# A change to a kernel

A Trainium2 kernel in raw Bass. Each change is traced through the code before it is run; then its result is given, and at the end why.

## The inputs

From the reference program:

~~~python
D_MODEL = 1024
BATCH = 1
SEQ = 256
DEPTH = 1
MEM_LEN = 256
HEAD_DIM = 64
N_HEADS = D_MODEL // HEAD_DIM
N_KV_GROUPS = 4
HEADS_PER_GROUP = N_HEADS // N_KV_GROUPS
CMP_BLOCK = 32
CMP_STRIDE = 16
SEL_BLOCK = 64
SEL_TOP_N = 16
WINDOW = 512
Q_BLOCK = 128
SEL_Q_CHUNK = 16
CONV_CH = D_MODEL
CONV_WIDTH = 31
X_HEADS = 4
X_HEAD_DIM = D_MODEL // X_HEADS
D_FF = int(math.ceil(8 * D_MODEL / 3 / 256)) * 256
REL_BUCKETS = 32
REL_MAX_DIST = 128
EPS = 1e-6
SPLIT_SIZES = (
    2 * CONV_CH,
    N_HEADS * HEAD_DIM,
    N_KV_GROUPS * HEAD_DIM,
    N_KV_GROUPS * HEAD_DIM,
    N_KV_GROUPS * HEAD_DIM,
    N_KV_GROUPS * HEAD_DIM,
    N_KV_GROUPS * HEAD_DIM,
    N_KV_GROUPS * HEAD_DIM,
    3 * N_HEADS,
    D_MODEL,
    D_MODEL,
)
N_IN = sum(SPLIT_SIZES)
SPLIT_POINTS = tuple(int(v) for v in np.cumsum(SPLIT_SIZES)[:-1])
D_MIX = D_MODEL
D_A = D_MIX // 2
D_B = D_MIX - D_A
A_GROUPS = 8
A_GROUP_DIM = D_A // A_GROUPS
CHUNK = 128
B_HEADS = 8
N_KEYS = 128
def setup_inputs(seed=0):
    out = dict(first_inputs(seed))
    for name, value in second_inputs(seed + 1).items():
        if name != "x":
            out[name + "_2"] = value
    return out
def setup_inputs(seed=0):
    import zlib
    import numpy as np
    out = dict(_drawn_inputs(seed))
    spreads = {}
    factors = {'norm_mix_g': 3.104,
     'conv_ln_g': 2.726,
     'norm_x_g': 6.649,
     'ln_v_g_2': 10.55,
     'ln_v_b_2': 9.861,
     'b_spatial_2': 10.412,
     'out_norm_a_g_2': 10.774,
     'out_norm_b_g_2': 10.305,
     'norm2_g_2': 9.936,
     'final_norm_g_2': 8.178,
     'conv_dw_b': 3.234,
     'conv_ln_b': 4.726,
     'norm_ffn_g': 4.305}
    for name, (base, spread) in spreads.items():
        noise = np.random.default_rng([zlib.crc32(name.encode()), seed]).standard_normal(out[name].shape)
        drawn = base * np.exp(spread * noise) if base else spread * noise
        out[name] = __import__('jax').numpy.asarray(drawn.astype(out[name].dtype))
    for name, factor in factors.items():
        out[name] = (out[name] * factor).astype(out[name].dtype)
    return out
~~~

## The kernel

This version passes the check below. Parts that the changes do not touch are left out, as marked.

~~~python
from contextlib import ExitStack
import math
import numpy as np
import concourse.bass as bass
from concourse import mybir
F32 = mybir.dt.float32
F32R = mybir.dt.float32r
BF16 = mybir.dt.bfloat16
U32 = mybir.dt.uint32
ALU = mybir.AluOpType
ACT = mybir.ActivationFunctionType
AX = mybir.AxisListType.X
P = 128
S = 256
TT = S // P
D = 1024
KC = D // P
RING = 4
# ... lines 19 to 22 left out
NH = G * R
CONV_W = 31
CMP_BLOCK, CMP_STRIDE = 32, 16
NCMP = (S - CMP_BLOCK) // CMP_STRIDE + 1
XH, XHD = 4, 256
FC = 22
H2, HD2 = 8, 64
PH, TOPK, NK = 8, 16, 128
# ... lines 31 to 36 stand in the diff
          ("ffn", 3 * FC), ("va", 4), ("q2", 4), ("k2", 4), ("ua", 4), ("v2", 4), ("wout2", 8),
          ("wq2", 2 * PH), ("expert_u", NEXP), ("expert_v", NEXP)]
FIRST, UNITS = {}, 0
PWOUT = [(0, 0), (0, 1), (0, 2), (1, 0), (0, 3), (1, 1), (0, 4), (1, 2), (0, 5), (1, 3), (0, 6), (1, 4), (0, 7), (1, 5), (1, 6), (1, 7)]
for _name, _n in STAGES:
    FIRST[_name] = UNITS
    UNITS += _n
(G_MIX, G_X, G_FFN, G_FINAL, G_NORM1, G_NORM2, CONV_B, CONV_LNG, CONV_LNB, G_OUT2, G_BOTH) = range(11)
def build(nc, stream, xT_d, memT_d, cols_d, dw_d, onehot_d, relb_d, pos_d, w1_d, w2_d, ident_d, iota_d,
          lnv_d, rope_d, wsT_d, bs_d, lc_d, skT_d, fg_d, out_d):
    ctx = ExitStack()
    with ctx:
        def sb(name, shape, dt=F32):
            return ctx.enter_context(nc.sbuf_tensor(name, shape, dt))
        def sem(name):
            return ctx.enter_context(nc.semaphore(name))
# ... lines 53 to 60 stand in the diff
        ident = sb("ident", [P, P])
        ones = sb("ones_mean", [P, P])
        std = sb("std", [P, S])
        act2 = sb("act_out", [P, 2, S])
        routeT = sb("routeT", [P, 3, S])
        hot = sb("onehots", [P, 2, TB, P])
        eps = sb("eps", [P, 1])
        spare = sb("spare", [P, 1])
        mx = sb("row_max", [P, 2, 6])
        sums = sb("row_sum", [P, 2, 6])
        rinv = sb("row_scale", [P, 2, 6])
        def at(offset, *dims):
            n = int(np.prod(dims))
            v = arena[:, offset:offset + n]
            if len(dims) == 2:
                v = v.rearrange("p (a b) -> p a b", a=dims[0])
            elif len(dims) == 3:
                v = v.rearrange("p (a b c) -> p a b c", a=dims[0], b=dims[1])
            elif len(dims) == 4:
                v = v.rearrange("p (a b c d) -> p a b c d", a=dims[0], b=dims[1], c=dims[2])
            return v
# ... lines 82 to 90 left out
        bias = at(17408, NH, 384)
# ... lines 92 to 143 left out
        cidx = at(26624, TT * PH, TOPK).bitcast(U32)
        cpart = at(26880, 2, TT * PH * TOPK).bitcast(U32)
        cpartb = at(27392, 256).bitcast(BF16).rearrange("p (t k a h) -> p t k a h", t=TT, k=2, a=TOPK)
        pick = at(27904, 3, TT, PH * TOPK)
        psm = at(28672, TT * PH)
        iota = at(28688, P)
        skT = at(28816, 2, P)
# ... lines 151 to 156 stand in the diff
        fsq = at(2048, TT, D)
        fg = hot[:].rearrange("p q t i -> p (q t i)")
        bank = [ctx.enter_context(nc.psum_tensor(f"bank{b}", [P, 512], F32)) for b in range(8)]
        bias_d = nc.dram_tensor("bias_rows", [NH, 512], F32, kind="Internal")
        landed = [sem(f"unit_landed{s}") for s in range(RING)]
        hi_ready = sem("hi_ready")
        first_half_hi, first_half_lo = sem("first_half_hi"), sem("first_half_lo")
        lo_ready = sem("lo_ready")
        unit_done = sem("unit_done")
        bank_free = [sem(f"bank_free{b}") for b in range(8)]
# ... lines 167 to 233 left out
        wout2_bank = sem("wout2_bank")
        ffn_bank = sem("ffn_bank")
        sk_s = sem("sk_s")
        routed = sem("routed")
        route_t = sem("route_t")
        c_exp = sem("c_exp")
# ... lines 240 to 247 stand in the diff
        fin_bank, fin_sq = sem("fin_bank"), sem("fin_sq")
        fin_out = sem("fin_out")
        fg_in = sem("fg_in")
        stored = sem("stored")
        U = FIRST
        (O_MEM, O_MIX, O_XV, O_CONV, O_Y, O_X, O_XO, O_FFN, O_2, O_MIX2, O_PEER, O_EXP) = range(12)
# ... lines 254 to 260 left out
        uses, filled, base = [0] * 8, {}, {}
# ... lines 262 to 268 left out
        def _(sp):
            def load(u, slot, guarded):
                if guarded:
                    sp.wait_ge(lo_ready, u - RING + 1)
                src = stream[u] if isinstance(u, int) else stream[bass.ds(u, 1)].rearrange("a p n -> p (a n)")
                sp.dma_start(raw[:, slot, :], src).then_inc(landed[slot], 16)
            for half in range(2):
                c = slice(half * KC // 2, (half + 1) * KC // 2)
# ... lines 277 to 286 left out
            for t in range(TT):
                for half in range(2):
                    n0 = slice(half * 512, (half + 1) * 512)
# ... lines 290 to 293 left out
        def _(pe):
            def take(b, name=None):
                if uses[b]:
                    pe.wait_ge(bank_free[b], uses[b])
                uses[b] += 1
                if name is not None:
                    filled[name] = (b, uses[b])
            def drained(*banks):
                for b in banks:
                    pe.wait_ge(bank_free[b], uses[b])
            def unit(u):
                pe.wait_ge(lo_ready, u + 1)
            def three(out, wh, wl, xh, xl, start, stop, **kw):
# ... lines 307 to 312 stand in the diff
                unit(u)
                take(b, name)
                for c in range(KC):
                    m = pe.matmul(bank[b][:, 0:S], whole[u // 2 % 2][:, c * P:(c + 1) * P], hf[:, c, :], start=c == 0, stop=c == KC - 1)
                m.then_inc(unit_done, 1)
            def project_cols(u, b, name=None, first=None, last=False):
# ... lines 319 to 324 left out
                for c in range(KC):
                    c0 = slice(c * P, (c + 1) * P)
# ... lines 327 to 330 left out
                    m = three(bank[b][:, 0:S], w_hi[:, s, c0], w_lo[:, s, c0], a_hi[:, c, :], a_lo[:, c, :],
                              c == 0, c == KC - 1)
                    if last and c < KC - 1:
                        m.then_inc(opnd_used, 1)
                m.then_inc(unit_done, 1)
            def chunk_of(u, b, c):
                c0 = slice(c * P, (c + 1) * P)
                m = three(bank[b][:, 0:S], w_hi[:, u % RING, c0], w_lo[:, u % RING, c0], a_hi[:, c, :], a_lo[:, c, :],
                          c == 0, c == KC - 1)
                if c == KC - 1:
                    m.then_inc(unit_done, 1)
# ... lines 342 to 355 left out
            def row_unit(u0, j, b, first=None):
# ... lines 357 to 369 left out
                m.then_inc(unit_done, 1)
# ... lines 371 to 465 left out
            def nsa_values(pair):
# ... lines 467 to 472 left out
                for b in range(2):
                    for kt in range(2):
                        for hh in both:
# ... lines 476 to 478 left out
                            pe.matmul(o[r, kt * P:S], vrows[:, kt, v0], pT[:, hh % 2, b, n], start=b == 0 and kt == 0, stop=False,
                                      skip_group_check=True)
                for hh in both:
                    c, r, g, gp = head(hh)
                    pe.matmul(o[r, 0:S], vcmp[0:NCMP, gp, r], pT[0:NCMP, hh % 2, :, 384:512], start=False, stop=True,
                              skip_group_check=True).then_inc(attended, 1)
# ... lines 485 to 502 left out
            def gate_half(n, half):
# ... lines 504 to 507 left out
                for c in range(half * KC // 2, (half + 1) * KC // 2):
                    c0 = slice(c * P, (c + 1) * P)
# ... lines 510 to 512 left out
                if half:
                    m.then_inc(unit_done, 1)
# ... lines 515 to 542 left out
            def rows_out(u, n, xh, xl, name, landed_bank):
# ... lines 544 to 547 left out
                for c in range(KC):
                    c0 = slice(c * P, (c + 1) * P)
# ... lines 550 to 553 left out
                m.then_inc(unit_done, 1)
# ... lines 555 to 624 left out
            def ffn_up(u, slot, b, free):
                pe.wait_ge(lo_ready, u + 1)
                if free is not None:
                    pe.wait_ge(bank_free[b], free)
                for c in range(KC):
                    c0 = slice(c * P, (c + 1) * P)
                    m = three(bank[b][:, 0:S], w_hi[:, slot, c0], w_lo[:, slot, c0], a_hi[:, c, :], a_lo[:, c, :],
                              c == 0, c == KC - 1)
                m.then_inc(unit_done, 1)
            def ffn_down(u, slot, f, par, first=False, last=False):
                pe.wait_ge(lo_ready, u + 1)
                pe.wait_ge(hid_ready, f + 1)
                for c in range(KC):
                    c0 = slice(c * P, (c + 1) * P)
# ... lines 639 to 642 left out
                m.then_inc(unit_done, 1)
# ... lines 644 to 802 left out
            def expert_up(u, slot, b, free, first=None):
                pe.wait_ge(lo_ready, u + 1)
                pe.wait_ge(bank_free[b], free)
                for c in range(KC):
                    c0 = slice(c * P, (c + 1) * P)
                    if first is not None:
                        chunk_ready(first, c)
                    m = three(bank[b][:, 0:S], w_hi[:, slot, c0], w_lo[:, slot, c0], a_hi[:, c, :], a_lo[:, c, :],
                              c == 0, c == KC - 1)
                m.then_inc(unit_done, 1)
            u0 = U["expert_u"]
            def early_four(i, first=None):
                for k in range(RING):
                    b = 4 + k % 2
                    expert_up(i * RING + (u0 + k), (u0 + k) % RING, b, i * 2 + (uses[b] + k // 2), first if k == 0 else None)
# ... lines 818 to 820 left out
            with pe.Fori(1, EARLY // RING - 1) as i:
# ... lines 822 to 827 left out
                m.then_inc(route_t, 1)
            early_four(EARLY // RING - 1)
            for b in (4, 5):
                uses[b] += EARLY // 2
            base["early"] = uses[4:6]
            base["blocks"] = uses[6:8]
# ... lines 834 to 849 stand in the diff
            def down_half(slot, par, t, half, last=False):
                t0 = slice(t * P, (t + 1) * P)
                n0 = slice(half * 512, (half + 1) * 512)
                o = bank[2 * t + half][:, :]
                pe.matmul(o, h_hi[:, par, t0], w_hi[:, slot, n0], start=False, stop=False, skip_group_check=True)
                pe.matmul(o, h_hi[:, par, t0], w_lo[:, slot, n0], start=False, stop=False, skip_group_check=True)
                return pe.matmul(o, h_lo[:, par, t0], w_hi[:, slot, n0], start=False, stop=last, skip_group_check=True)
            def expert_down(u, slot, n, par):
                pe.wait_ge(lo_ready, u + 1)
                pe.wait_ge(ehid_ready, n + 1)
                for t in range(TT):
                    for half in range(2):
                        m = down_half(slot, par, t, half)
                m.then_inc(unit_done, 1)
            def last_two(u, n):
                for t in range(TT):
                    for half in range(2):
                        for k in range(2):
                            if t == 0 and half == 0:
                                pe.wait_ge(lo_ready, u + k + 1)
                                pe.wait_ge(ehid_ready, n + k + 1)
                            m = down_half((u + k) % RING, (n + k) % 2, t, half, last=k == 1)
                        m.then_inc(fin_bank, 1)
            u0 = U["expert_v"]
            with pe.Fori(0, NEXP // RING - 1) as i:
                for k in range(RING):
                    expert_down(i * RING + (u0 + k), (u0 + k) % RING, i * RING + k, k % 2)
            for n in range(NEXP - RING, NEXP - 2):
                expert_down(u0 + n, (u0 + n) % RING, n, n % 2)
            last_two(u0 + NEXP - 2, NEXP - 2)
        @block.gpsimd
        def _(pool):
# ... lines 882 to 897 left out
            def bias_rows(pair):
                rows = bass.AP(bias_d, 2 * pair * 512 + 1, [[1, P], [512, 2], [1, 384]])
                pool.dma_start(bias[:, 2 * pair:2 * pair + 2, :], rows).then_inc(bias_in[pair % 2], 16)
# ... lines 901 to 916 left out
            for kv in range(2):
                pool.wait_ge(unit_done, U["uconv"] + 14 + 3 * kv)
                pool.dma_start(w1[:, kv, :, :].rearrange("p a b -> p (a b)"), w1_d[kv]).then_inc(w1_in, 16)
            for hh in range(NH):
# ... lines 921 to 937 left out
                for pair, after_head in enumerate((1, 3, 9)):
                    if hh == after_head:
                        pool.wait_ge(taps, 2 * (CONV_W - 1) * (pair + 1))
                        if pair == 0:
                            pool.tensor_tensor(csum, cacc[:, 0, :], cacc[:, 1, :], ALU.add).then_inc(csum_seq, 1)
                        else:
                            pool.wait_ge(csum_seq, 2 * pair - 1)
                            pool.tensor_tensor(csum, csum, cacc[:, 2 * pair, :], ALU.add).then_inc(csum_seq, 1)
                            pool.wait_ge(csum_seq, 2 * pair)
                            pool.tensor_tensor(csum, csum, cacc[:, 2 * pair + 1, :], ALU.add).then_inc(csum_seq, 1)
# ... lines 948 to 964 left out
            for n in range(BLOCKS):
                q = n % 2
                if n >= 2:
                    pool.wait_ge(wall_ps, n - 1)
                for j in range(TB):
                    token = slice(n * TB + j, n * TB + j + 1)
                    ins = pool.tensor_scalar(hot[:, q, j, :], iota_k[:], routeT[:, 1, token], None, ALU.is_equal)
                ins.then_inc(hot_built, 1)
            pool.wait_ge(wall_ps, BLOCKS)
            pool.dma_start(fg, fg_d.to_broadcast([P, D])).then_inc(fg_in, 16)
        @block.scalar
        def _(act):
            rounded, seq = [0], [0]
            def hi(u, slot):
                act.wait_ge(landed[slot], (u - slot) * (16 // RING) + 16)
                if not isinstance(u, int) or u >= RING:
                    act.wait_ge(unit_done, u - RING + 1)
                dst = whole[u // 2 % 2] if isinstance(u, int) and u in WHOLE else w_hi[:, slot, :]
                act.activation(dst, raw[:, slot, :], ACT.Copy).then_inc(hi_ready, 1)
# ... lines 984 to 991 left out
            def from_unit(u):
                hi_to(u + RING)
                act.wait_ge(unit_done, u + 1)
            def copy_cols(name, n, dst, scale=1.0, func=ACT.Copy):
                from_unit(U[name] + n)
                b, _ = filled[(name, n)]
                act.activation(dst, bank[b][:, 0:S], func, scale=scale).then_inc(bank_free[b], 1)
            def copy_rows(name, first, dst, scale=1.0, func=ACT.Copy):
                from_unit(first + 3)
                for t in range(TT):
                    b, _ = filled[(name, t)]
                    act.activation(dst[t], bank[b][:, :], func, scale=scale).then_inc(bank_free[b], 1)
            def norm(k, b=3):
                act.wait_ge(norm_sum, k + 1)
                act.activation(std[:], bank[b][:, 0:S], ACT.Sqrt, bias=eps[:, 0:1]).then_inc(bank_free[b], 1)
# ... lines 1007 to 1015 left out
            def operand(k, source, ready):
                hi_to(FIRST_USE[k] + RING - 2)
                for c in range(KC):
                    if c < KC - 1:
                        act.wait_ge(opnd_used, RELEASED[k] + c + 1)
                    else:
                        act.wait_ge(unit_done, FIRST_USE[k])
                    ready(c)
                    act.activation(a_hi[:, c, :], source(c), ACT.Copy).then_inc(opnd_hi, 1)
# ... lines 1025 to 1027 left out
            def row_std(v, n):
                act.wait_ge(stat_ready, n)
                act.activation(v, v, ACT.Sqrt, bias=eps[:, 0:1]).then_inc(stat_std, 1)
            for half in range(2):
                act.wait_ge(mem_in[half], 16)
                for c in range(half * KC // 2, (half + 1) * KC // 2):
                    act.activation(a_hi[:, c, :], hf[:, c, :], ACT.Copy).then_inc(opnd_hi, 1)
                if half == 0:
                    act.wait_ge(landed[0], 16)
                    act.activation(w_hi[:, 0, 0:D // 2], raw[:, 0, 0:D // 2], ACT.Copy).then_inc(first_half_hi, 1)
                    act.activation(w_hi[:, 0, D // 2:D], raw[:, 0, D // 2:D], ACT.Copy).then_inc(hi_ready, 1)
# ... lines 1039 to 1041 left out
            for j in range(8):
# ... lines 1043 to 1048 left out
                if j == 2:
                    act.wait_ge(brow_done, 1)
                    act.activation(brow[0:NH, S:2 * S], bank[2][0:NH, 0:S], ACT.Copy, scale=-1.0).then_inc(bank_free[2], 1)
# ... lines 1052 to 1119 left out
            def gate_copy(n, b=7):
                act.wait_ge(unit_done, U["gattn"] + n + 1)
                dst = gatt[:, n, :] if n < KC else gcon[:, n - KC, :]
                act.activation(dst, bank[b][:, 0:S], ACT.Copy).then_inc(bank_free[b], 1)
            def probs_out(hh):
# ... lines 1125 to 1128 left out
                for b in range(2):
                    act.activation(pT[:, s, b, :], bank[4 + b][:, :], ACT.Copy).then_inc(bank_free[4 + b], 1)
            def nsa_out(pair):
                act.wait_ge(attended, 2 * pair + 2)
                b, _ = filled[("o", pair)]
                act.activation(qT[:, pair, :], bank[b][:, 0:S], ACT.Copy).then_inc(bank_free[b], 1)
# ... lines 1135 to 1161 left out
            act.activation(std[:], bank[1][:, 0:S], ACT.Sqrt, bias=eps[:, 0:1]).then_inc(bank_free[1], 1)
            hi_to(U["xv"] + 3 + RING)
            for c in range(KC):
                act.wait_ge(conv_ln, c + 1)
                act.activation(sq[:, c, :], hf[:, c, :], ACT.Silu, bias=cols[:, CONV_LNB, c:c + 1]).then_inc(conv_act, 1)
            copy_rows("xv0", U["xv"], [vx[:, t, 0:512] for t in range(TT)])
            for j in range(4):
                if j < 3:
                    hi_to(U["xv"] + 4 + j + RING)
                act.wait_ge(unit_done, U["xv"] + 4 + j + 1)
                for c in (2 * j, 2 * j + 1):
                    act.wait_ge(conv_act, c + 1)
                    act.activation(a_hi[:, c, :], sq[:, c, :], ACT.Copy).then_inc(opnd_hi, 1)
            copy_rows("xv1", U["xv"] + 4, [vx[:, t, 512:1024] for t in range(TT)])
            for i, (kind, n) in enumerate(PWOUT):
                hi_to(U["pwout"] + i + RING)
                if kind == 1 and n + 2 < KC or i == 1 or i == 2:
                    k = n + 2 if kind == 1 else i - 1
                    act.wait_ge(y_ready, k + 1)
                    if k >= 2:
                        act.wait_ge(unit_done, pwout_unit(1, k - 2) + 1)
                    act.activation(h_hi[:, k % 2, :], hf[:, k, :], ACT.Copy).then_inc(opnd_hi, 1)
            def tail_operand(name, k, gain, released):
                act.wait_ge(unit_done, FIRST_USE[k] - 1)
                for c in range(KC):
                    emptied(act, (name, c // 2))
                    if c == released:
                        act.wait_ge(unit_done, FIRST_USE[k])
                    act.activation(a_hi[:, c, :], xT[:, c, :], ACT.Copy, scale=cols[:, gain, c:c + 1]).then_inc(opnd_hi, 1)
# ... lines 1191 to 1193 left out
            def x_exp(h):
# ... lines 1195 to 1198 left out
                for t in range(TT):
                    ins = act.activation(xprob[:, s, t * S:(t + 1) * S], bank[6][:, t * S:(t + 1) * S], ACT.Exp,
                                         bias=mx[:, s, t:t + 1], scale=-1.0, accum_out=sums[:, s, t:t + 1])
                ins.then_inc(bank_free[6], 1)
            def x_copy(h):
# ... lines 1204 to 1206 left out
                act.activation(xpT[:, h % 2, :], bank[7][:, :], ACT.Copy).then_inc(bank_free[7], 1)
            def x_hi(h):
                for k in range(2):
# ... lines 1210 to 1212 left out
                    act.activation(dst[:, c, :], bank[(4 if h else 2) + k][:, 0:S], ACT.Copy).then_inc(opnd_hi, 1)
# ... lines 1214 to 1244 left out
            def ffn_hi(par, f):
                act.wait_ge(ffn_prod, f + 1)
                act.activation(h_hi[:, par, :], act2[:, par, :], ACT.Copy).then_inc(hid_hi, 1)
# ... lines 1248 to 1275 left out
            act.activation(std[0:2, :], bank[b][0:2, 0:S], ACT.Copy).then_inc(bank_free[b], 1)
# ... lines 1277 to 1283 left out
            act.activation(std[:], bank[7][:, 0:S], ACT.Sqrt, bias=eps[:, 0:1], scale=float(D)).then_inc(bank_free[7], 1)
            act.wait_ge(col_std, 4)
            def copy_scaled(name, dst, col, func=ACT.Copy):
                from_unit(U[name] + 3)
                for t in range(TT):
                    b, _ = filled[(name, t)]
                    act.activation(dst[:, t, :], bank[b][:, :], func, scale=col[:, t:t + 1]).then_inc(bank_free[b], 1)
# ... lines 1291 to 1296 left out
            def rotated_copies(n):
                for half in range(2):
                    act.wait_ge(qk_t, 2 * n + half + 1)
                    act.activation(qk2T[:, n, 2 * half:2 * half + 2, :].rearrange("p a b -> p (a b)"), bank[6 + half][:, :],
                                   ACT.Copy).then_inc(bank_free[6 + half], 1)
# ... lines 1302 to 1311 left out
            def probs_copy(h):
                b = 6 + h % 2
                act.wait_ge(p2t, h + 1)
                act.activation(pT2[:, h, :], bank[b][:, :], ACT.Copy).then_inc(bank_free[b], 1)
            def mix_hi(half):
                for c in range(4):
                    k = 4 * half + c
                    act.wait_ge(mix_t, 2 * half + c // 2 + 1)
                    act.activation(a_hi[:, k, :], bank[6 + c // 2][:, (c % 2) * S:(c % 2 + 1) * S], ACT.Copy,
                                   scale=cols[:, G_OUT2, k:k + 1]).then_inc(opnd_hi, 1)
# ... lines 1322 to 1342 left out
            def subkey_copy(hp):
                act.wait_ge(sk_s, hp + 1)
                b, _ = filled[("sk", hp)]
                act.activation(sc[:, :, hp, :], bank[b][:, 0:S].rearrange("p (t k) -> p t k", t=TT), ACT.Copy)\
                   .then_inc(bank_free[b], 1)
            for j in range(2 * PH):
# ... lines 1349 to 1353 left out
                if j == 9:
                    act.wait_ge(col_sum, 2)
                    act.activation(rcol, bank[7][:, 0:S:P], ACT.Copy).then_inc(bank_free[7], 1)
# ... lines 1357 to 1360 left out
            def early_gelu(i, k):
                u = u0 + k
                act.wait_ge(unit_done, i * RING + (u + 1))
                tile = wall[:, bass.ds(i * RING + k, 1), :].rearrange("p a t -> p (a t)")
                act.activation(tile, bank[4 + k % 2][:, 0:S], ACT.Gelu_apprx_tanh).then_inc(bank_free[4 + k % 2], 1)
                if not (isinstance(i, int) and k == RING - 1):
                    hi(i * RING + (u + 4), (u + 4) % RING)
            hi(u0 + RING - 1, (u0 + RING - 1) % RING)
            with act.Fori(0, EARLY // RING - 5) as i:
                for k in range(RING):
                    early_gelu(i, k)
            act.wait_ge(c_sub, 1)
            for t in range(TT):
                act.activation(pick[:, 2, t, :], pick[:, 2, t, :], ACT.Exp, scale=rcol[:, t:t + 1]).then_inc(c_exp, 1)
            with act.Fori(EARLY // RING - 5, EARLY // RING - 1) as i:
                for k in range(RING):
# ... lines 1377 to 1404 stand in the diff
                act.wait_ge(unit_done, n + u0)
                hidden_hi(n + 1, (k + 1) % 2)
                hi(n + (u0 + 3), (u0 + k + 3) % RING)
            with act.Fori(0, BLOCKS // RING - 1) as i:
                for k in range(RING):
# ... lines 1410 to 1417 stand in the diff
                    down(i, k)
            for n in range(NEXP - RING, NEXP - 1):
                act.wait_ge(unit_done, u0 + n)
                hidden_hi(n + 1, (n + 1) % 2)
                hi_end = u0 + n + 3
                if hi_end < UNITS:
                    hi(hi_end, hi_end % RING)
# ... lines 1425 to 1431 left out
            def fin_std(t):
                act.wait_ge(stat_ready, TT + 3 + t)
                act.activation(rinv[:, 0, t:t + 1], rinv[:, 0, t:t + 1], ACT.Sqrt, bias=eps[:, 0:1], scale=1.0 / D).then_inc(stat_std, 1)
# ... lines 1435 to 1439 left out
        def _(dve):
            split_done, seq = [0], [0]
            def lo(u, slot):
                dve.wait_ge(hi_ready, u + 1)
                n = 1 if isinstance(u, int) and u in WHOLE else D
                dve.tensor_tensor(w_lo[:, slot, 0:n], raw[:, slot, 0:n], (raw if n == 1 else w_hi)[:, slot, 0:n].bitcast(F32), ALU.subtract)\
                   .then_inc(lo_ready, 1)
# ... lines 1447 to 1454 left out
            def from_unit(u):
                lo_to(u + RING)
                dve.wait_ge(unit_done, u + 1)
# ... lines 1458 to 1476 left out
            def residual(name):
                for j in range(KC):
                    from_unit(U[name] + j)
                    b, _ = filled[(name, j)]
                    dve.tensor_tensor(xT[:, j, :], bank[b][:, 0:S], xT[:, j, :], ALU.add).then_inc(bank_free[b], 1)
                for j in range(KC):
                    emptied(dve, (name, j))
            for half in range(2):
                for c in range(half * KC // 2, (half + 1) * KC // 2):
                    dve.wait_ge(opnd_hi, c + 1)
                    dve.tensor_tensor(a_lo[:, c, :], hf[:, c, :], a_hi[:, c, :].bitcast(F32), ALU.subtract).then_inc(opnd_ready, 1)
                if half == 0:
# ... lines 1489 to 1492 left out
                    dve.tensor_tensor(w_lo[:, 0, D // 2:D], raw[:, 0, D // 2:D], w_hi[:, 0, D // 2:D].bitcast(F32), ALU.subtract)\
                       .then_inc(lo_ready, 1)
# ... lines 1495 to 1511 left out
            def glu(j):
                dve.wait_ge(unit_done, U["uconv"] + 2 * j + 2)
# ... lines 1514 to 1614 left out
            dve.tensor_tensor(csum, csum, cacc[:, KC - 1, :], ALU.add).then_inc(csum_done, 1)
# ... lines 1616 to 1632 left out
            for j in range(4):
                if j < 3:
                    lo_to(U["xv"] + 4 + j + RING)
                for c in (2 * j, 2 * j + 1):
                    dve.wait_ge(opnd_hi, KC * O_CONV + c + 1)
                    dve.tensor_tensor(a_lo[:, c, :], sq[:, c, :], a_hi[:, c, :].bitcast(F32), ALU.subtract).then_inc(opnd_ready, 1)
            def mixed_chunk(j):
                lo_to(pwout_unit(0, j) + RING)
                dve.wait_ge(unit_done, pwout_unit(0, j) + 1)
                dve.wait_ge(gate_sig, 2)
                b, _ = filled[("pw", j)]
                dve.tensor_tensor(cacc[:, j, :], bank[b][:, 0:S], gcon[:, j, :], ALU.mult).then_inc(bank_free[b], 1)
                emptied(dve, ("pw", j))
                dve.tensor_tensor(hf[:, j, :], cacc[:, j, :], qT[:, j, :], ALU.add).then_inc(y_ready, 1)
# ... lines 1647 to 1659 left out
            def add_bank(name, b, landed_bank, units):
                if b < 3:
                    dve.wait_ge(landed_bank, b + 1)
                else:
                    dve.wait_ge(unit_done, units)
                v = xT[:, 2 * b:2 * b + 2, :].rearrange("p a b -> p (a b)")
                dve.tensor_tensor(v, v, bank[b][:, :], ALU.add).then_inc(bank_free[b], 1)
            def rest_bank(name, b, k, gain):
                emptied(dve, (name, b))
                for c in (2 * b, 2 * b + 1):
                    dve.wait_ge(opnd_hi, KC * k + c + 1)
                    dve.scalar_tensor_tensor(a_lo[:, c, :], xT[:, c, :], cols[:, gain, c:c + 1], a_hi[:, c, :].bitcast(F32),
                                             ALU.mult, ALU.subtract).then_inc(opnd_ready, 1)
# ... lines 1673 to 1737 left out
            def ffn_pre(u, par):
                dve.wait_ge(unit_done, u + 1)
                dve.tensor_tensor(act2[:, par, :], bank[4 + 2 * par][:, 0:S], std[:], ALU.mult)\
                   .then_inc(bank_free[4 + 2 * par], 1)
            def ffn_gate(u, par, f, n):
                dve.wait_ge(unit_done, u + 2)
# ... lines 1744 to 1747 left out
                dve.tensor_tensor(act2[:, par, :], gate[:, par, :], act2[:, par, :], ALU.mult).then_inc(ffn_prod, 1)
# ... lines 1749 to 1781 left out
            dve.tensor_tensor(pcol, bank[6][:, 1:2 * TT:2], pcol, ALU.add).then_inc(bank_free[b], 1)
# ... lines 1783 to 1787 left out
            dve.tensor_scalar(pcolq, pcol, -HD2 ** -0.5, None, ALU.mult).then_inc(col_std, 1)
# ... lines 1789 to 1799 left out
            for t in range(TT):
# ... lines 1801 to 1805 left out
                dve.tensor_tensor(va[:, t, :], va[:, t, :], lnv[:, 1, :], ALU.add).then_inc(ln2, 1)
# ... lines 1807 to 1872 left out
            def mix_lo(half):
                for c in range(4):
                    k = 4 * half + c
                    dve.wait_ge(opnd_hi, KC * O_MIX2 + (k // 2 + 1) * 2)
                    dve.scalar_tensor_tensor(a_lo[:, k, :], bank[6 + c // 2][:, (c % 2) * S:(c % 2 + 1) * S], cols[:, G_OUT2, k:k + 1],
                                             a_hi[:, k, :].bitcast(F32), ALU.mult, ALU.subtract).then_inc(mix_split, 1)
# ... lines 1879 to 1945 left out
            def lookups(t):
# ... lines 1947 to 1950 left out
                after(dve.tensor_tensor(prod.rearrange("p k j (a h) -> p (k j) a h", h=PH), eq.rearrange("p k j (a h) -> p (k j) a h", h=PH),
                                        idxb[:, t, :, :, :].rearrange("p k j h -> p (k j) h").unsqueeze(2).to_broadcast([P, 2 * TOPK, TOPK, PH]),
                                        ALU.mult))
                early_lo(1)
                after(dve.tensor_tensor(eq[:, :, 0:8, :], prod[:, :, 0:8, :], prod[:, :, 8:16, :], ALU.add))
                after(dve.tensor_tensor(prod[:, :, 0:4, :], eq[:, :, 0:4, :], eq[:, :, 4:8, :], ALU.add))
                early_lo(1)
                after(dve.tensor_tensor(eq[:, :, 0:2, :], prod[:, :, 0:2, :], prod[:, :, 2:4, :], ALU.add))
                for k in range(2):
                    ins = dve.tensor_tensor(pick[:, k, t, :].rearrange("p (h a) -> p a h", h=PH),
                                            eq[:, k, 0, :].rearrange("p (a h) -> p a h", h=PH),
                                            eq[:, k, 1, :].rearrange("p (a h) -> p a h", h=PH), ALU.add)
# ... lines 1963 to 1970 left out
            after(dve.tensor_reduce(psm, w3, AX, ALU.add))
            after(dve.reciprocal(psm, psm))
            for t in range(TT):
                w3 = pick[:, 2, t, :].rearrange("p (h k) -> p h k", k=TOPK)
                ins = dve.tensor_tensor(w3, w3, psm[:, t * PH:(t + 1) * PH].unsqueeze(2).to_broadcast([P, PH, TOPK]), ALU.mult)
            ins.then_inc(routed, 1)
            lo_to(U["expert_u"] + EARLY - 1)
            for t in range(TT):
                emptied(dve, ("route", t))
            def build_hots(n):
# ... lines 1981 to 2003 stand in the diff
                                  h_hi[:, par, :].bitcast(F32), ALU.subtract).then_inc(ehid_ready, 1)
            build_hots(0)
            lo_to(U["expert_u"] + EARLY + RING - 1)
            for q in range(2):
                dve.wait_ge(bank_free[4 + q], base["early"][q])
            u0 = U["expert_u"] + EARLY
            for n in range(BLOCKS):
                if n + 1 < BLOCKS:
# ... lines 2012 to 2025 stand in the diff
                    lo(i * RING + (u0 + k + 3), (u0 + k + 3) % RING)
            for n in range(NEXP - RING, NEXP - 1):
                hidden_lo(n + 1, (n + 1) % 2)
                if u0 + n + 3 < UNITS:
                    lo(u0 + n + 3, (u0 + n + 3) % RING)
            dve.wait_ge(fg_in, 16)
            for t in range(TT):
                dve.wait_ge(fin_sq, t + 1)
                dve.tensor_tensor(rinv[:, 0, t:t + 1], sums[:, t, 0:1], sums[:, t, 1:2], ALU.add).then_inc(stat_ready, 1)
                dve.wait_ge(stat_std, 4 + t)
                after(dve.reciprocal(rinv[:, 0, t:t + 1], rinv[:, 0, t:t + 1]))
                for half in range(2):
                    n0 = slice(half * 512, (half + 1) * 512)
                    dve.scalar_tensor_tensor(fin[:, t, n0], bank[2 * t + half][:, :], rinv[:, 0, t:t + 1], fg[:, n0], ALU.mult, ALU.mult)\
# ... lines 2040 to 2114 left out
~~~

## The check

Each version is built for the chip and then run in the instruction-level simulator with its race detector on. The run must end, and the outputs must be finite and agree with the reference within bounds. A version can fail by a data race, a semaphore race, a deadlock, NaN or inf, wrong values, a read of memory that it has not written, or a refusal by the build. The simulator fills memory that was never written with NaN and refuses most reads of bytes that still belong to an earlier tile. The race detector takes semaphore waits and drains, with what follows from them, as order. Queue order serves between TensorE's matmuls and transposes, except in the row-tile case below; on another engine it does not order a compute instruction's write after an earlier compute instruction's read, whatever the distance. It also counts as data races, when nothing orders them, two engines on one PSUM bank and 32-partition quadrant, reads included; two matmuls from different row tiles of one tiling mode into one bank and quadrant; and two Pool instructions in which different Q7 cores both read or both write the same 16 partitions, the cores being counted from each operand's start partition. A wait on an engine's compute instruction covers its earlier compute instructions. Most reads of SBUF or PSUM bytes last written under another tensor's name are refused, padding included.

## Change 1, to the kernel above

~~~diff
--- before.py
+++ after.py
@@ -31,6 +31,7 @@
 NEXP = 128
 EARLY = NEXP // 2
 TB = 4
+ACT_ROWS = 2
 BLOCKS = S // TB
 STAGES = [("xk", 8), ("uconv", 16), ("kc", 2), ("vc", 2), ("q", 8), ("ks", 2), ("kw", 2), ("gates", 1), ("v", 4),
           ("gattn", 8), ("gconv", 8), ("xv", 8), ("pwout", 16), ("xq", 8), ("xo", 8),
@@ -53,8 +54,8 @@
         raw = sb("ring_raw", [P, RING, D])
         w_hi = sb("ring_hi", [P, RING, D], F32R)
         w_lo = sb("ring_lo", [P, RING, D], F32R)
-        a_hi = sb("operand_hi", [P, KC, S], F32R)
-        a_lo = sb("operand_lo", [P, KC, S], F32R)
+        a_parts = sb("operand_parts", [P, 2, KC, S], F32R)
+        a_hi, a_lo = a_parts[:, 0, :, :], a_parts[:, 1, :, :]
         h_hi = sb("hidden_hi", [P, 2, S], F32R)
         h_lo = sb("hidden_lo", [P, 2, S], F32R)
         arena = sb("arena", [P, P * S])
@@ -151,6 +152,8 @@
         iota_k = sb("iota_k", [P, P])
         wall = at(0, P, S)
         act_hot = act2[:].rearrange("p a (b i) -> p (a b) i", i=NEXP)
+        late = at(0, 2, S)
+        minus_weight = at(512, S)
         std_hot = std[:].rearrange("p (b i) -> p b i", i=NEXP)
         row_hot = [[act_hot[:, j, :] for j in range(TB)], [std_hot[:, 0, :], std_hot[:, 1, :], ident[:], ones[:]]]
         fin = at(0, TT, D)
@@ -240,8 +243,13 @@
         c_sub = sem("c_sub")
         steps_built = sem("steps_built")
         tile_act = sem("tile_act")
+        late_gated = sem("late_gated")
         hot_built = sem("hot_built")
         hot_ready = sem("hot_ready")
+        hot_by_act = sem("hot_by_act")
+        weights_negated = sem("weights_negated")
+        tile_half = sem("tile_half")
+        distances = sem("distances")
         wall_ps = sem("wall_ps")
         ehid_hi = sem("ehid_hi")
         ehid_ready = sem("ehid_ready")
@@ -307,6 +315,11 @@
                 pe.matmul(out, wh, xh, start=start, stop=False, **kw)
                 pe.matmul(out, wh, xl, start=False, stop=False, **kw)
                 return pe.matmul(out, wl, xh, start=False, stop=stop, **kw)
+            def side_by_side(b, slot, c, start, stop):
+                c0 = slice(c * P, (c + 1) * P)
+                pe.matmul(bank[b][:, :].rearrange("p (a s) -> p a s", a=2), w_hi[:, slot, c0], a_parts[:, :, c, :],
+                          start=start, stop=False, skip_group_check=True)
+                return pe.matmul(bank[b][:, 0:S], w_lo[:, slot, c0], a_hi[:, c, :], start=False, stop=stop, skip_group_check=True)
             def chunk_ready(k, c):
                 pe.wait_ge(opnd_ready, READY[k] - KC + c + 1)
             def project_whole(u, b, name):
@@ -834,16 +847,23 @@
             def weight_block(n, q, free):
                 pe.wait_ge(hot_ready, n + 1)
                 pe.wait_ge(hot_built, n + 1)
+                pe.wait_ge(hot_by_act, n + 1)
                 pe.wait_ge(bank_free[6 + q], free)
                 for j in range(TB):
                     m = pe.matmul(bank[6 + q][:, j * NEXP:(j + 1) * NEXP], hot[:, q, j, :], row_hot[q][j],
                                   start=True, stop=True)
                 m.then_inc(wall_ps, 1)
+            def late_up(u, slot, b, free):
+                pe.wait_ge(lo_ready, u + 1)
+                pe.wait_ge(bank_free[b], free)
+                for c in range(KC):
+                    m = side_by_side(b, slot, c, c == 0, c == KC - 1)
+                m.then_inc(unit_done, 1)
             u0 = U["expert_u"] + EARLY
             with pe.Fori(0, BLOCKS // RING) as i:
                 for k in range(RING):
                     weight_block(i * RING + k, k % 2, i * 2 + (uses[6 + k % 2] + k // 2))
-                    expert_up(i * RING + (u0 + k), (u0 + k) % RING, 4 + k % 2, i * 2 + (uses[4 + k % 2] + k // 2))
+                    late_up(i * RING + (u0 + k), (u0 + k) % RING, 4 + k % 2, i * 2 + (uses[4 + k % 2] + k // 2))
             for b in (4, 5, 6, 7):
                 uses[b] += BLOCKS // 2
             base["late"] = uses[4:8]
@@ -1377,28 +1397,57 @@
                     early_gelu(i, k)
             for t in range(TT):
                 act.wait_ge(route_t, t + 1)
+                act.activation(minus_weight[:, t * P:(t + 1) * P], bank[6 + t][:, 256:384], ACT.Copy, scale=-1.0).then_inc(weights_negated, 1)
                 act.activation(routeT[:, :, t * P:(t + 1) * P], bank[6 + t][:, 0:384].rearrange("p (a b) -> p a b", a=3), ACT.Copy)\
                    .then_inc(bank_free[6 + t], 1)
             for k in range(RING):
                 early_gelu(EARLY // RING - 1, k)
             for q in range(2):
                 emptied(act, ("route", q))
+            act.wait_ge(weights_negated, TT)
             u0 = U["expert_u"] + EARLY
             def hidden_hi(n, par):
                 act.activation(h_hi[:, par, :], wall[:, bass.ds(n, 1), :].rearrange("p a t -> p (a t)"), ACT.Copy)\
                    .then_inc(ehid_hi, 1)
+            def hot_distances(n):
+                if n >= 2:
+                    act.wait_ge(wall_ps, n - 1)
+                for j in range(TB - ACT_ROWS, TB):
+                    token = slice(n * TB + j, n * TB + j + 1)
+                    ins = act.activation(row_hot[n % 2][j], iota_k[:], ACT.Abs, bias=routeT[:, 0, token], scale=-1.0)
+                ins.then_inc(distances, 1)
+            def hot_weights(n):
+                act.wait_ge(distances, n + 1)
+                for j in range(TB - ACT_ROWS, TB):
+                    row, token = row_hot[n % 2][j], slice(n * TB + j, n * TB + j + 1)
+                    ins = act.activation(row, row, ACT.Relu, bias=routeT[:, 2, token], scale=minus_weight[:, token])
+                ins.then_inc(hot_by_act, 1)
+            def late_gelu(n):
+                gated = min(TB * (n + 2), S)
+                act.wait_ge(bank_free[4 + n % 2], base["early"][n % 2] + n // 2 + 1)
+                if gated < S:
+                    act.activation(wall[:, EARLY + n, gated:S], late[:, n % 2, gated:S], ACT.Gelu_apprx_tanh)
+                act.activation(late[:, n % 2, 0:gated], late[:, n % 2, 0:gated], ACT.Gelu_apprx_tanh).then_inc(tile_act, 1)
+            hot_distances(0)
+            hot_weights(0)
             for n in range(BLOCKS):
                 q = n % 2
-                gated = TB * (n + 1)
                 hi(u0 + n + 3, (u0 + n + 3) % RING)
-                if n == BLOCKS - 1:
+                if n + 1 < BLOCKS:
+                    hot_distances(n + 1)
+                if n:
+                    late_gelu(n - 1)
+                if n + 1 < BLOCKS:
+                    hot_weights(n + 1)
+                else:
                     for b in range(2):
                         act.wait_ge(bank_free[6 + b], base["late"][2 + b])
                     hidden_hi(0, 0)
+                if n >= 2:
+                    act.wait_ge(late_gated, n - 1)
                 act.wait_ge(unit_done, u0 + n + 1)
-                if gated < S:
-                    act.activation(wall[:, EARLY + n, gated:S], bank[4 + q][:, gated:S], ACT.Gelu_apprx_tanh)
-                act.activation(bank[4 + q][:, 0:gated], bank[4 + q][:, 0:gated], ACT.Gelu_apprx_tanh).then_inc(tile_act, 1)
+                act.activation(late[:, q, :], bank[4 + q][:, S:2 * S], ACT.Copy).then_inc(tile_half, 1)
+            late_gelu(BLOCKS - 1)
             u0 = U["expert_v"]
             def down(i, k):
                 n = i * RING + k
@@ -1410,8 +1459,7 @@
                     down(i, k)
             for k in range(RING):
                 if k == RING - 1:
-                    for q in range(2):
-                        act.wait_ge(bank_free[4 + q], base["late"][q])
+                    act.wait_ge(late_gated, BLOCKS)
                 down(BLOCKS // RING - 1, k)
             with act.Fori(BLOCKS // RING, NEXP // RING - 1) as i:
                 for k in range(RING):
@@ -1981,23 +2029,27 @@
                 q = n % 2
                 if n >= 2:
                     dve.wait_ge(wall_ps, n - 1)
-                for j in range(TB):
+                for j in range(TB - ACT_ROWS):
                     token = slice(n * TB + j, n * TB + j + 1)
                     ins = dve.tensor_scalar(row_hot[q][j], iota_k[:], routeT[:, 0, token], routeT[:, 2, token], ALU.is_equal, ALU.mult)
                 ins.then_inc(hot_ready, 1)
             def gate_block(n):
-                q, done, tokens = n % 2, EARLY + n, slice(n * TB, (n + 1) * TB)
+                q, done, tokens = n % 2, EARLY + max(n - 1, 0), slice(n * TB, (n + 1) * TB)
                 dve.wait_ge(wall_ps, n + 1)
                 w = bank[6 + q][:, :].rearrange("p (t i) -> p i t", t=TB)
                 v = wall[:, 0:done, tokens]
                 dve.tensor_tensor(v, w[:, 0:done, :], v, ALU.mult)
                 dve.tensor_copy(wall[:, done:NEXP, tokens], w[:, done:NEXP, :]).then_inc(bank_free[6 + q], 1)
+            def sum_tile(n):
+                q = n % 2
+                dve.wait_ge(tile_half, n + 1)
+                dve.tensor_tensor(late[:, q, :], bank[4 + q][:, 0:S], late[:, q, :], ALU.add).then_inc(bank_free[4 + q], 1)
             def gate_tile(n):
-                q = n % 2
+                gated, last = min(TB * (n + 2), S), min(n + 1, BLOCKS - 1)
                 dve.wait_ge(tile_act, n + 1)
-                dve.wait_ge(bank_free[6 + q], base["blocks"][q] + n // 2 + 1)
-                v = wall[:, EARLY + n, 0:TB * (n + 1)]
-                dve.tensor_tensor(v, bank[4 + q][:, 0:TB * (n + 1)], v, ALU.mult).then_inc(bank_free[4 + q], 1)
+                dve.wait_ge(bank_free[6 + last % 2], base["blocks"][last % 2] + last // 2 + 1)
+                v = wall[:, EARLY + n, 0:gated]
+                dve.tensor_tensor(v, late[:, n % 2, 0:gated], v, ALU.mult).then_inc(late_gated, 1)
             def hidden_lo(n, par):
                 dve.wait_ge(ehid_hi, n + 1)
                 dve.tensor_tensor(h_lo[:, par, :], wall[:, bass.ds(n, 1), :].rearrange("p a t -> p (a t)"),
@@ -2012,14 +2064,16 @@
                     build_hots(n + 1)
                 gate_block(n)
                 lo(u0 + n + 3, (u0 + n + 3) % RING)
+                if n:
+                    gate_tile(n - 1)
                 if n == BLOCKS - 1:
                     for q in range(2):
                         dve.wait_ge(bank_free[6 + q], base["late"][2 + q])
                     hidden_lo(0, 0)
-                gate_tile(n)
+                sum_tile(n)
+            gate_tile(BLOCKS - 1)
             u0 = U["expert_v"]
-            for q in range(2):
-                dve.wait_ge(bank_free[4 + q], base["late"][q])
+            dve.wait_ge(late_gated, BLOCKS)
             with dve.Fori(0, NEXP // RING - 1) as i:
                 for k in range(RING):
                     hidden_lo(i * RING + (k + 1), (k + 1) % 2)
~~~

### Trace

1. The diff in order.
- Constants: `ACT_ROWS = 2`.
- Buffers: `a_parts` replaces `a_hi` and `a_lo`, at the same total size.
- Views: `late = at(0, 2, S)` and `minus_weight = at(512, S)` in the arena.
- Semaphores: `late_gated`, `hot_by_act`, `weights_negated`, `tile_half`, `distances`.
- PE: `side_by_side` fills all 512 columns of bank 4 or 5. `weight_block` also waits `hot_by_act`. `late_up` replaces `expert_up` in the late loop.
- ACT: it negates the weights, builds rows 2 and 3 of each hot block, copies the upper half of the bank to `late`, and applies gelu in `late` one block later.
- DVE: it builds rows 0 and 1, adds the halves in `sum_tile`, and gates one tile later. The final waits move to `late_gated`.

2. `side_by_side` arithmetic. The first matmul has moving operand `a_parts[:, :, c, :]`, shape [128, 2, 256], which is 512 columns, one bank and the permitted maximum. Columns 0:256 get wh·xh and 256:512 get wh·xl. The second matmul adds wl·xh to 0:256. The start at c = 0 clears the bank bits and writes every column; later writes accumulate. The halves sum to the old three products. In partition terms dim 0 is the 128 partitions. The values are right.

3. Bank 4 or 5 hand-over. ACT reads `bank[4 + q][:, S:2 * S]` after `unit_done` u0+n+1 and increments `tile_half`. DVE `sum_tile` waits `tile_half` n+1 before reading the same bank, so the two readers never overlap. Its increment of `bank_free[4+q]` then covers both before PE refills. One increment per tile remains, so `i * 2 + (uses + k // 2)` still counts correctly.

4. The hot rows. ACT forms |idx − i| with `bias=routeT[:, 0, token], scale=-1.0`, then relu(w − w·|idx − i|). At distance 0 this gives w, and at distance 1 or more it gives 0 or below before relu, for w positive from the softmax. `distances` n+1 is waited between the two passes. Block 0 uses `act_hot` 2 and 3; block 1 uses `ident` and `ones`. ACT has waited `route_t` 2, which follows PE's transposes, so PE's earlier reads of those are finished. From n = 2 the `wall_ps` n−1 wait protects the rows. PE waits `hot_by_act` n+1. These hold.

5. Progress. ACT trip 1: `hot_distances(2)` waits `wall_ps` 1, and PE block 0 needs `hot_by_act` 1, given before the loop. `late_gelu(0)` waits DVE `sum_tile(0)`, which needs `tile_half` 1 from ACT trip 0. On trip n = 2 ACT waits `late_gated` 1, from `gate_tile(0)` in DVE trip 1, which needs `tile_act` 1 from ACT trip 1. On n = 63, `late_gated` 62 comes from DVE trip 62. After the loop `late_gelu(63)` gives `tile_act` 64, then `late_gated` 64. No cycle appears.

6. The lagged gating. `done` = 64 + max(n−1, 0). For n = 2, gate_block(2) multiplies rows 0..64 at tokens 8..11. Row 64 tokens 8:256 were written by `late_gelu(0)` with gated = 8, and DVE had waited `tile_act` 1 in gate_tile(0) on trip 1. Row 65 holds copied weights for tokens 0..11, and gate_tile(1) uses 0:12. The last tile has gated = 256. The block accounting closes.

7. Where do the new views live? The arena is [P, P*S], 32768 elements, and `wall = at(0, P, S)` covers all of it. `at(0, 2, S)` is elements 0..511, which are exactly `wall` rows 0 and 1. `minus_weight` is 512..767, row 2. Are those rows free? `early_gelu` writes `wall[:, bass.ds(i * RING + k, 1), :]`, so trip 0 puts the gelu of experts 0, 1, 2 and 3 in rows 0..3. They stay live: `gate_block` does `v = wall[:, 0:done, tokens]` and multiplies in place over every block. `hidden_hi(0, 0)` reads row 0 only when the late loop ends. The rows are not free.

8. `minus_weight` first. ACT writes row 2 with −w after expert 2's gelu is there. The gelu is lost, and nothing later restores it: `gate_block` multiplies −w by the weight. That makes the hidden row for expert 2 wrong. In ordering terms, block n's tokens of row 2 are read by `hot_weights(n)` before `hot_by_act`, then `wall_ps`, then DVE's write, so this view is ordered, merely destructive.

9. `late` next, trip 0. DVE: `dve.wait_ge(wall_ps, n + 1)` with value 1, then the in-place multiply reads and writes rows 0..63, tokens 0..3. ACT: `act.activation(late[:, q, :], bank[4 + q][:, S:2 * S], ACT.Copy)` writes row 0, tokens 0..255, after `unit_done` u0+1. Does anything put DVE before ACT? PE's late_up(0) needs `lo_ready` u0+1, already given by `lo_to(... EARLY + RING - 1)` before the loop, and the old bank 4 count. It does not need gate_block(0). ACT's `late_gated` wait starts only at n = 2. Does anything put ACT before DVE? `wall_ps` 1 needs `hot_by_act` 1, issued before the copy; `tile_half` is waited only in sum_tile, after gate_block. So neither direction is ordered, and tokens 0..3 of row 0 are written on both engines.

10. Later trips. On n = 1, ACT writes row 1 while gate_block(1) touches row 1 tokens 4..7; again no wait joins them. ACT's in-place gelu of `late[:, 0, 0:8]` on trip 1 also meets gate_block(1) on row 0 tokens 4..7: ACT waited for sum_tile(0), which precedes gate_block(1), and DVE waits `tile_act` only after it. A middle trip repeats this. Even under lucky timing rows 0 and 1 hold late-expert data at the end, so experts 0 and 1 are wrong too.

11. Weighing. The arithmetic, semaphores and bank use close, while the placement of `late` and `minus_weight` over live rows 0..2 does not. Wrong values are certain, but they would show only at the final comparison. The unordered ACT and DVE accesses to arena elements 0..3 on the first late trip are present on every schedule, and the race detector should meet them during the run. The forecast is a data race on the arena between ACT's copy into `late` and DVE's `gate_block`, with wrong values behind it.

Verdict before the run: it fails with a data race (chance of passing: 3 in 100).

### Result

The version failed with a data race.

~~~text
RaceCondition: Single-core race (core 0)
WRITE(arena) without proper synchronization with prior op WRITE(arena) which is DVE instruction #1472, but this WRITE is only synchronized with DVE instructions through #1467.
Prior Instruction I-11565 : DVE TensorTensor wait:S[wall_ps]>=1 out=[dt.float32@arena_set:[[32768, 128], [256, 64], [1, 4]]] in=[dt.float32@bank6_set:[[512, 128], [1, 64], [128, 4]], dt.float32@arena_set:[[32768, 128], [256, 64], [1, 4]]] op=AluOpType.mult 
Current Instruction I-7980 : ACT Activation wait:S[unit_done]>=276 out=[dt.float32@arena_set:[[32768, 128], [1, 256]]] in=[dt.float32@bank4_set+256:[[512, 128], [1, 256]], 0, 1, 0] func=ActivationFunctionType.Copy  update:S[tile_half]++1
~~~

## Trying a fix

Steps 7 to 9 found it: DVE #1472, after `wall_ps` 1, is `gate_block(0)`'s multiply of 64 rows; ACT's write after `unit_done` 276 is the copy into `late`. Both views need storage outside live `wall` rows; `h_lo` and `h_hi` likely sit idle until the down projection.

~~~diff
--- before.py
+++ after.py
@@ -153,6 +153,6 @@
         wall = at(0, P, S)
         act_hot = act2[:].rearrange("p a (b i) -> p (a b) i", i=NEXP)
-        late = at(0, 2, S)
-        minus_weight = at(512, S)
+        late = h_lo[:, :, :].bitcast(F32)
+        minus_weight = h_hi[:, 1, :].bitcast(F32)
         std_hot = std[:].rearrange("p (b i) -> p b i", i=NEXP)
         row_hot = [[act_hot[:, j, :] for j in range(TB)], [std_hot[:, 0, :], std_hot[:, 1, :], ident[:], ones[:]]]
@@ -2070,4 +2070,5 @@
                     for q in range(2):
                         dve.wait_ge(bank_free[6 + q], base["late"][2 + q])
+                    dve.wait_ge(late_gated, BLOCKS - 1)
                     hidden_lo(0, 0)
                 sum_tile(n)
~~~

The views leave `wall` and add no SBUF. `late_gated` 63 orders `gate_tile(62)`'s read of slot 0 before `hidden_lo(0, 0)`; `late_gated` 64 frees slot 1. The last `minus_weight` read precedes `hot_by_act` 64, hence the last up unit, which ACT awaits before `hidden_hi(1, 1)`. Risks are a left-out alias of the hidden buffers and a build rule against plain fp32 writes into float32r tensors. Success is more likely than not. Chance of passing: 73 in 100.

The patched version was refused by the build.

~~~text
DOES NOT COMPILE: [INTERNAL_ERROR] [NCC_INLA001] Unhandled exception with message: === BIR verification failed ===
Reason: Instruction output is consumed by FP32r matmult I-2283 but is not rounded to FP32r
Instruction: I-7941
Opcode: Activation
Instruction Source: (Activation: I-7941)Source Kernel "kernel:"File "kernel.py",line 1400
Output index: 0
Argument AP:
Access Pattern: [[512,128],[1,128]]
Offset: 256
Memory Location: {hidden_hi}@SB<0,82048>(128x2048)#Internal DebugInfo: <hidden_hi||[128, 2, 256]>
[cut]
~~~

### A second try, on top of the first

The first try's cause is not refuted, but its patch fell short at the build, before any race check. Activation I-7941 writes 128 elements at offset 256 of `hidden_hi`, which is `minus_weight` in `h_hi[:, 1, :]`; its plain fp32 output shares a buffer that float32r matmul I-2283 consumes. The bitcast `late` in `h_lo` would likely meet the same rule. Both views therefore need float32r writes that lose nothing. A rounded -2w keeps w at distance 0 and stays below -w, so relu is exactly 0 elsewhere. The copied half is wh·xl, already small, so rounding it costs little. The full sum must stay fp32: it goes back into the PSUM bank, with gelu and gating there. `late_gated` then counts sums, and `gate_tile` releases the bank.

~~~diff
--- before.py
+++ after.py
@@ -153,6 +153,6 @@
         wall = at(0, P, S)
         act_hot = act2[:].rearrange("p a (b i) -> p (a b) i", i=NEXP)
-        late = h_lo[:, :, :].bitcast(F32)
-        minus_weight = h_hi[:, 1, :].bitcast(F32)
+        late = h_lo
+        minus_weight = h_hi[:, 1, :]
         std_hot = std[:].rearrange("p (b i) -> p b i", i=NEXP)
         row_hot = [[act_hot[:, j, :] for j in range(TB)], [std_hot[:, 0, :], std_hot[:, 1, :], ident[:], ones[:]]]
@@ -1398,5 +1398,5 @@
             for t in range(TT):
                 act.wait_ge(route_t, t + 1)
-                act.activation(minus_weight[:, t * P:(t + 1) * P], bank[6 + t][:, 256:384], ACT.Copy, scale=-1.0).then_inc(weights_negated, 1)
+                act.activation(minus_weight[:, t * P:(t + 1) * P], bank[6 + t][:, 256:384], ACT.Copy, scale=-2.0).then_inc(weights_negated, 1)
                 act.activation(routeT[:, :, t * P:(t + 1) * P], bank[6 + t][:, 0:384].rearrange("p (a b) -> p a b", a=3), ACT.Copy)\
                    .then_inc(bank_free[6 + t], 1)
@@ -1421,12 +1421,12 @@
                 for j in range(TB - ACT_ROWS, TB):
                     row, token = row_hot[n % 2][j], slice(n * TB + j, n * TB + j + 1)
-                    ins = act.activation(row, row, ACT.Relu, bias=routeT[:, 2, token], scale=minus_weight[:, token])
+                    ins = act.activation(row, row, ACT.Relu, bias=routeT[:, 2, token], scale=minus_weight[:, token].bitcast(F32))
                 ins.then_inc(hot_by_act, 1)
             def late_gelu(n):
                 gated = min(TB * (n + 2), S)
-                act.wait_ge(bank_free[4 + n % 2], base["early"][n % 2] + n // 2 + 1)
+                act.wait_ge(late_gated, n + 1)
                 if gated < S:
-                    act.activation(wall[:, EARLY + n, gated:S], late[:, n % 2, gated:S], ACT.Gelu_apprx_tanh)
-                act.activation(late[:, n % 2, 0:gated], late[:, n % 2, 0:gated], ACT.Gelu_apprx_tanh).then_inc(tile_act, 1)
+                    act.activation(wall[:, EARLY + n, gated:S], bank[4 + n % 2][:, gated:S], ACT.Gelu_apprx_tanh)
+                act.activation(bank[4 + n % 2][:, 0:gated], bank[4 + n % 2][:, 0:gated], ACT.Gelu_apprx_tanh).then_inc(tile_act, 1)
             hot_distances(0)
             hot_weights(0)
@@ -1460,5 +1460,6 @@
             for k in range(RING):
                 if k == RING - 1:
-                    act.wait_ge(late_gated, BLOCKS)
+                    for q in range(2):
+                        act.wait_ge(bank_free[4 + q], base["late"][q])
                 down(BLOCKS // RING - 1, k)
             with act.Fori(BLOCKS // RING, NEXP // RING - 1) as i:
@@ -2044,5 +2045,5 @@
                 q = n % 2
                 dve.wait_ge(tile_half, n + 1)
-                dve.tensor_tensor(late[:, q, :], bank[4 + q][:, 0:S], late[:, q, :], ALU.add).then_inc(bank_free[4 + q], 1)
+                dve.tensor_tensor(bank[4 + q][:, 0:S], bank[4 + q][:, 0:S], late[:, q, :].bitcast(F32), ALU.add).then_inc(late_gated, 1)
             def gate_tile(n):
                 gated, last = min(TB * (n + 2), S), min(n + 1, BLOCKS - 1)
@@ -2050,5 +2051,5 @@
                 dve.wait_ge(bank_free[6 + last % 2], base["blocks"][last % 2] + last // 2 + 1)
                 v = wall[:, EARLY + n, 0:gated]
-                dve.tensor_tensor(v, late[:, n % 2, 0:gated], v, ALU.mult).then_inc(late_gated, 1)
+                dve.tensor_tensor(v, bank[4 + n % 2][:, 0:gated], v, ALU.mult).then_inc(bank_free[4 + n % 2], 1)
             def hidden_lo(n, par):
                 dve.wait_ge(ehid_hi, n + 1)
@@ -2075,5 +2076,6 @@
             gate_tile(BLOCKS - 1)
             u0 = U["expert_v"]
-            dve.wait_ge(late_gated, BLOCKS)
+            for q in range(2):
+                dve.wait_ge(bank_free[4 + q], base["late"][q])
             with dve.Fori(0, NEXP // RING - 1) as i:
                 for k in range(RING):
~~~

Every engine write to the hidden buffers is now float32r, and `wall` stays untouched by temporaries. Each bank still gets one release per tile, so the counts hold. `late_up(n + 2)` now needs `gate_tile(n)`, reached in DVE trip n + 1 without needing that unit, so no cycle closes. `late_gated` 63 still protects slot 0. The risks are a left-out use of the hidden buffers and a race in unprinted lines; passing is likelier. Chance of passing: 80 in 100.

The patched version passed the check.

The pass confirms the new placement, with the sum, gelu and gating in banks 4 and 5, and not each hunk alone; the patched version was not run on a chip. It is a cure. `late_up(n + 2)` now waits for `gate_tile(n)`, so the bank's early release is given up. The wait for `late_gated` 63 is redundant now: `late_gelu(62)` waits for it before `hidden_hi(0, 0)`. "float32r writes that lose nothing" is untrue of `late`, whose copy is rounded. That the hidden buffers are otherwise idle was a guess at left-out lines.

## Why change 1 failed

The rule comes from the race message: a write must be synchronised with another engine's prior write to the same bytes. Before change 1 the late gelu worked in place in `bank[4 + q]` and wrote `wall` only from row 64 up, so it never touched rows 0 to 63.

The first try met a second rule, as the build message shows: an Activation's output into a buffer that a float32r matmul consumes must be rounded to float32r. The bitcast `minus_weight` broke it; the part of the message that is shown names no write to `late`, for which the same is inferred. Change 1 itself had kept those views in the arena.

A chip would be harmed by change 1. The Trainium skill's architecture overview calls unsynchronised concurrent access a real hazard, and by the code the overwritten gelu rows are lost under any timing (not run).

The trace in hindsight. The trace's forecast was right. Step 9 decided it: "neither direction is ordered, and tokens 0..3 of row 0 are written on both engines" is the reported pair.

Step 7 has a false phrase: "reads row 0 only when the late loop ends". `hidden_hi(0, 0)` stands inside trip 63, before that trip's own copy into `late`.

Step 4's claim that `route_t` 2 "follows PE's transposes" rests partly on left-out lines.

The result settles the missing order on trip 0. The races of step 10 and the lost values of steps 8 and 10 follow from the code but were not run by themselves. The patched version has neither, because both views have left `wall`.

The first try's forecast leaned towards a pass but named the risk that came true, plain fp32 writes into float32r tensors. The second try's forecast of a pass held.

To carry over. When a change adds a scratch view into a shared arena, list every live view over the same offsets. Then check that each engine's write through the new view is ordered with the old view's accesses and destroys nothing still needed. When the view moves to another buffer, check also which dtype that buffer's consumers demand of every write.
